# A change to a kernel

A Trainium2 kernel in Tile for eight cores. Each change is traced through the code before it is run; then its result is given, and at the end why.

## The inputs

From the reference program:

~~~python
D_MODEL = 1024
BATCH = 1
SEQ = 512
DEPTH = 1
CHUNK = 64
RET_HEADS = 8
RET_QK_DIM = 64
RET_V_DIM = 128
DSA_HEADS = 8
DSA_HEAD_DIM = 64
DSA_KV_LATENT = 128
IDX_HEADS = 8
IDX_DIM = 64
IDX_TOPK = 256
Q_BLOCK = 128
N_BUCKETS = 32
MAX_DISTANCE = 128
N_GROUPS = 4
EXPERTS_PER_GROUP = 4
N_EXPERTS = N_GROUPS * EXPERTS_PER_GROUP
EXPERT_FF = 256
EXPERT_TOPK = 2
MOE_BLOCK = 4096
ROPE_BASE = 10000.0
NORM_EPS = 1e-6
GN_EPS = 1e-5
IN_SPLITS = (RET_HEADS * RET_QK_DIM, RET_HEADS * RET_QK_DIM, RET_HEADS * RET_V_DIM, RET_HEADS * RET_V_DIM,
             DSA_HEADS * DSA_HEAD_DIM, DSA_KV_LATENT, IDX_HEADS * IDX_DIM, IDX_DIM, IDX_HEADS)
D_IN = sum(IN_SPLITS)
kernel_name = "chunk_causal_retention_dsa_hmoe_block"
_drawn_inputs = setup_float32
def setup_float32(seed: int = 0) -> dict:
    key = jax.random.key(0)
    ks = jax.random.split(key, 24)
    f = jnp.float32
    L, D = DEPTH, D_MODEL
    RV = RET_HEADS * RET_V_DIM
    DV = DSA_HEADS * DSA_HEAD_DIM
    def nrm(k, shape, scale):
        return jax.random.normal(k, shape, f) * scale
    def gain(k, shape):
        return 1.0 + 0.05 * jax.random.normal(k, shape, f)
    return {
        "x": nrm(ks[0], (BATCH, SEQ, D), 1.0),
        "c": nrm(ks[1], (BATCH, D), 1.0),
        "w_ada": nrm(ks[2], (L, D, 6 * D), 0.5 * D ** -0.5),
        "b_ada": nrm(ks[3], (L, 6 * D), 0.01),
        "norm_mix_g": gain(ks[4], (L, D)),
        "w_in": nrm(ks[5], (L, D, D_IN), D ** -0.5),
        "ret_gn_g": gain(ks[6], (L, RV)),
        "dsa_kv_norm_g": gain(ks[7], (L, DSA_KV_LATENT)),
        "w_dsa_kv_up": nrm(ks[8], (L, DSA_KV_LATENT, 2 * DSA_HEAD_DIM), DSA_KV_LATENT ** -0.5),
        "rel_bias": nrm(ks[9], (N_BUCKETS, DSA_HEADS), 0.5),
        "w_ret_out": nrm(ks[10], (L, RV, D), RV ** -0.5),
        "w_dsa_out": nrm(ks[11], (L, DV, D), DV ** -0.5),
        "w_gate": nrm(ks[12], (L, D, 2 * D), D ** -0.5),
        "b_gate": nrm(ks[13], (L, 2 * D), 0.01),
        "w_o": nrm(ks[14], (L, D, D), D ** -0.5),
        "norm_ffn_g": gain(ks[15], (L, D)),
        "w_group_router": nrm(ks[16], (L, D, N_GROUPS), D ** -0.5),
        "b_group_router": nrm(ks[17], (L, N_GROUPS), 0.01),
        "w_expert_router": nrm(ks[18], (L, D, N_EXPERTS), D ** -0.5),
        "b_expert_router": nrm(ks[19], (L, N_EXPERTS), 0.01),
        "w_exp_gate": nrm(ks[20], (L, N_EXPERTS, D, EXPERT_FF), D ** -0.5),
        "w_exp_up": nrm(ks[21], (L, N_EXPERTS, D, EXPERT_FF), D ** -0.5),
        "w_exp_down": nrm(ks[22], (L, N_EXPERTS, EXPERT_FF, D), EXPERT_FF ** -0.5),
        "norm_final_g": gain(ks[23], (D,)),
    }
def setup_float32(seed=0):
    import zlib
    import numpy as np
    out = dict(_drawn_inputs(seed))
    spreads = {}
    factors = {'b_ada': 4.94,
     'norm_mix_g': 3.725,
     'ret_gn_g': 8.0,
     'dsa_kv_norm_g': 8.0,
     'rel_bias': 4.734,
     'b_gate': 8.0,
     'norm_ffn_g': 3.402,
     'b_group_router': 8.0,
     'b_expert_router': 35.953}
    for name, (base, spread) in spreads.items():
        noise = np.random.default_rng([zlib.crc32(name.encode()), seed]).standard_normal(out[name].shape)
        drawn = base * np.exp(spread * noise) if base else spread * noise
        out[name] = __import__('jax').numpy.asarray(drawn.astype(out[name].dtype))
    for name, factor in factors.items():
        out[name] = (out[name] * factor).astype(out[name].dtype)
    return out
def setup_inputs():
    return {k: jnp.asarray(v).astype(jnp.bfloat16) for k, v in setup_float32(0).items()}
~~~

## The kernel

This version passes the check below. Parts that the changes do not touch are left out, as marked.

~~~python
import math
import ml_dtypes
import numpy as np
import concourse.bass as bass
from concourse import mybir
AF = mybir.ActivationFunctionType
ALU = mybir.AluOpType
AX = mybir.AxisListType
BF = mybir.dt.bfloat16
F16 = mybir.dt.float16
F32 = mybir.dt.float32
I16 = mybir.dt.int16
ALL = [list(range(8))]
RING = ("core_a", "core_b", "hbm")
NEG = -30000.0
NBIAS = 584
ROUNDS = 4
LEVELS = 5 ** ROUNDS
def input_shard_spec():
    return {
        "c": (None, RING),
        "w_ada": (None, RING, None),
        "w_gate": (None, None, RING),
        "b_gate": (None, RING),
        "ret_gn_g": (None, RING),
        "w_exp_gate": (None, RING, None, None),
        "w_exp_up": (None, RING, None, None),
        "w_exp_down": (None, RING, None, None),
    }
def _rel_bucket(rel):
    n = np.abs(rel)
    nf = np.maximum(n, 1).astype(np.float32)
    large = 8 + (np.log(nf / np.float32(8)) / np.float32(math.log(128 / 8)) * np.float32(8)).astype(np.int32)
    large = np.minimum(large, 15)
    return (rel > 0).astype(np.int32) * 16 + np.where(n < 8, n, large)
def _tables():
# ... lines 37 to 39 left out
    E = np.zeros((128, 4, 128))
# ... lines 41 to 43 left out
    for par in range(2):
# ... lines 45 to 56 left out
    for par in range(2):
# ... lines 58 to 74 left out
    t["cos"] = np.tile(np.cos(ang), (4, 1))
    t["sin"] = np.tile(np.sin(ang), (4, 1))
# ... lines 77 to 85 left out
    t["iota"] = np.tile(np.arange(8), (128, 1))
# ... lines 87 to 116 left out
SHARE = dict(
    rl="C8", wa2="C8", w2="C8", ys="D8", wvgg="D8", wa1="G4", hfg="I4", wA="E20", wo="E20", wdo="B8",
    P="G4", hid="G4", sl="H4", PT="I4", hb="I4", sd="H4",
    hf="f2a", u32="f2a", mixa="f2a", hgf="f2b", xn="f2b", mixb="f2b", junk="f2c", vf="f2c", vm="f2d", xoT="f2g", Ef="f2e", gb="f2e",
)
def kernel(tc, ins, outs):
    nc = tc.nc
    V, S, G, T, SP = nc.vector, nc.scalar, nc.gpsimd, nc.tensor, nc.sync
# ... lines 125 to 132 left out
    scr = nc.dram_tensor("bias_scr", [8, NBIAS], BF)
# ... lines 134 to 136 left out
    wada = ins["w_ada"].rearrange("l p d -> (l p) d")
    win = ins["w_in"].rearrange("l (k p) d -> p (l k) d", p=128)
    from contextlib import ExitStack
    with ExitStack() as es:
        sb = es.enter_context(tc.sbuf_pool(name="sb", bufs=1))
        pp = es.enter_context(tc.psum_pool(name="pp", bufs=4))
        def st(shape, dt, name):
            return sb.tile(shape, dt, name=name, tag=SHARE.get(name, name))
        def ps(shape, name, dt=F32, tag="ps"):
            return pp.tile(shape, dt, name=name, tag=tag)
        m1 = st([128, 16], F32, "m1"); m1g = st([128, 8, 16], F32, "m1g")
        m2 = st([128, 32], F32, "m2"); m2g = st([128, 8, 32], F32, "m2g")
        ikx = st([128, 64], F32, "ikx"); ikg = st([128, 8, 64], F32, "ikg")
        lax = st([128, 64], F16, "lax"); lag = st([128, 8, 64], F16, "lag")
        uo = st([128, 2, 8, 64], F16, "uo"); uG = st([128, 8, 8, 64], F16, "uG")
        rt_s = st([128, 8, 64], F16, "rt_s"); rt_r = st([128, 8, 64], F16, "rt_r")
        gt_s = st([128, 8, 2, 64], F16, "gt_s"); gt_r = st([128, 8, 2, 64], F16, "gt_r")
        u2 = [st([128, 4, 64], BF, f"u2{i}") for i in range(2)]; ug = [st([128, 8, 4, 64], BF, f"ug{i}") for i in range(2)]
        gT = st([16, 64], F16, "gT"); gTg = st([16, 8, 64], F16, "gTg")
        yr = [st([128, 8, 4, 64], BF, f"yr{i}") for i in range(2)]
        os_ = st([64, 1024], BF, "os_"); og = nc.dram_tensor("og_dram", [64, 8, 1024], BF)
        cc = es.enter_context(tc.collective(
            replica_groups=ALL,
            shared_outs=[t[:] for t in (m1g, m2g, ikg, lag, uG, rt_r, gt_r, ug[0], ug[1], gTg, yr[0], yr[1])] + [og[:, :, :]],
            sems=13))
        sems = list(cc.sems)
        def gather(dst, src, i):
            inc = cc.remote_dma_broadcast_einops(dst, src, remote_sem=sems[i], repeat="R p f -> S p R f")
            cc.wait_inc(sems[i], inc, acquire=[dst])
        def a2a(dst, src, i):
            inc = cc.remote_dma_broadcast_einops(dst, src, remote_sem=sems[i], rearrange="R p S f -> S p R f")
            cc.wait_inc(sems[i], inc, acquire=[dst])
        def gate(ap):
            G.memset(ap, 0.0)
        es.enter_context(tc.manual_schedule())
        identb = st([128, 128], BF, "identb")
# ... lines 173 to 184 left out
        for a, b in ((0, 768), (768, 1408), (1408, 2048)):
            SP.dma_start(wa1[:, a:b], wada[:, a:b])
        pid = SP.partition_id()
        xo = st([64, 1024], BF, "xo")
        SP.dma_start(xo[:], x2.rearrange("(j c i) d -> c j i d", j=8, c=8)[bass.ds(pid, 1)].rearrange("o j i d -> (o j) i d"))
        wA = st([128, 8, 1224], BF, "wA")
        wdq, wdkv, wiq, wik, wiw = wA[:, :, 0:512], wA[:, :, 512:640], wA[:, :, 640:1152], wA[:, :, 1152:1216], wA[:, :, 1216:1224]
        for k in range(8):
            SP.dma_start(wA[:, k, 512:], win[:, k, 3584:4296])
        Ef = st([64, 512], F32, "Ef")
        SP.dma_start(Ef[:], ef_d[:, :])
        blob = st([128, blob_np.shape[1]], F16, "blob")
# ... lines 197 to 199 left out
        def C(nm_):
            a, n = cols[nm_]
            return blob[:, a:a + n]
# ... lines 203 to 205 left out
        SP.dma_start(relb[:], ins["rel_bias"][:, :])
        hot = st([32, NBIAS], BF, "hot")
        SP.dma_start(hot[:], hot_d[bass.ds(pid, 1)].rearrange("o b m -> b (o m)"))
        wkv = st([128, 128], BF, "wkv")
        SP.dma_start(wkv[:], ins["w_dsa_kv_up"].rearrange("l p d -> p (l d)"))
        wqk = st([128, 8, 2, 64], BF, "wqk")
        for s in range(2):
            SP.dma_start(wqk[:, :, s], win[:, :, s * 512:(s + 1) * 512].rearrange("p k (c d) -> p k c d", c=8)[:, :, bass.ds(pid, 1), :].rearrange("p k o d -> p k (o d)"))
        iqbd = st([128, 4, 2, 4, 16], F32, "iqbd")
        dqbd = st([128, 4, 2, 4, 16], F16, "dqbd")
        wsel = st([128, 4, 4, 2, 16], F32, "wsel")
        mhalf = st([128, 8], F32, "mhalf")
        V.memset(mhalf[:], -0.5)
        V.memset(iqbd[:], 0.0)
        V.memset(dqbd[:], 0.0)
        V.memset(wsel[:], 0.0)
        onesf = st([128, 128], F32, "onesf")
        V.memset(onesf[:], 1.0)
        lo = st([128, 1], F32, "lo")
        V.memset(lo[:], 0.0)
        wps = ps([128, 256], "wps", tag="lg")
        def heat(n):
            for _ in range(n):
                T.matmul(wps[:], warm[:, 0:128], warm[:], start=True, stop=True)
        heat(5)
        cps = ps([128, 1], "cps")
        T.matmul(cps[:], crow[:], oneb[:], start=True, stop=True)
        heat(4)
        cth = st([128, 1], F32, "cth"); scT = st([128, 2], F16, "scT"); scF = st([128, 1], F32, "scF"); cT = st([128, 1], F32, "cT")
        S.activation(cth[:], cps[:], AF.Tanh, scale=0.5)
        V.tensor_scalar(cT[:], cps[:], 0.5, None, op0=ALU.mult)
        V.scalar_tensor_tensor(scF[:], cth[:], 1.0, cT[:], op0=ALU.add, op1=ALU.mult)
        V.tensor_copy(scT[:, 0:1], scF[:])
        V.tensor_tensor(scT[:, 1:2], scF[:], scT[:, 0:1], op=ALU.subtract)
        mps = ps([128, 16, 2], "mps")
        for m in range(16):
            T.matmul(mps[:, m], wa1[:, m * 128:(m + 1) * 128], scT[:], start=True, stop=True)
        V.tensor_reduce(m1[:], mps[:], axis=AX.X, op=ALU.add)
        gather(m1g[:], m1[:], 0)
        junk = st([128, 1024], BF, "junk")
        ss = st([64, 3], F32, "ss"); msx = st([64, 1], F32, "msx"); rstd = st([64, 1], F32, "rstd")
        S.activation(junk[0:64, 0:512], xo[:, 0:512], AF.Square, accum_out=ss[:, 0:1])
        V.scalar_tensor_tensor(junk[0:64, 512:], xo[:, 512:], 1.0, xo[:, 512:], op0=ALU.mult, op1=ALU.mult, accum_out=ss[:, 1:2])
        G.tensor_tensor(ss[:, 2:3], ss[:, 0:1], ss[:, 1:2], op=ALU.add)
# ... lines 250 to 265 left out
        vT = st([128, 96], F32, "vT")
        V.tensor_copy(vT[:], vps[:])
        ident = st([128, 128], F16, "ident")
# ... lines 269 to 294 left out
        for a in range(2):
            for k in range(8):
                T.matmul(ikp[:], wikw[:, k].rearrange("p a b -> p (a b)"), uo[:, a, k], start=(a == 0 and k == 0), stop=(a == 1 and k == 7))
        S.copy(ikx[:], ikp[:])
        gather(ikg[:], ikx[:], 1)
        gather(uG[:].rearrange("p r k q -> p r (k q)"), uo[:, 0].rearrange("p k q -> p (k q)"), 2)
        gate(blob[0:1, nc2:nc2 + 2])
        def loadw(dst, src, nk, wid):
            for k in range(0, nk, 2):
                SP.dma_start(dst[:, k, 0:704], src[:, k, 0:704])
                SP.dma_start(dst[:, k + 1, 0:704], src[:, k + 1, 0:704])
                SP.dma_start(dst[:, k:k + 2, 704:wid], src[:, k:k + 2, 704:wid])
        wvgg = st([128, 8, 4, 128], BF, "wvgg")
        wvg = wvgg[:, :, 0:2]
        wg = wvgg[:, :, 2:4].rearrange("p k a b -> p k (a b)")
        SP.dma_start(blob[:, nc2:nc3], blob_d[:, nc2:nc3])
        for s in (1, 0):
            SP.dma_start(wvg[:, :, s], win[:, :, 1024 + s * 1024:2048 + s * 1024].rearrange("p k (c d) -> p k c d", c=8)[:, :, bass.ds(pid, 1), :].rearrange("p k o d -> p k (o d)"))
            if s:
                SP.dma_start(blob[:, nc3:], blob_d[:, nc3:])
        for k in range(0, 8, 2):
            SP.dma_start(wA[:, k:k + 2, 0:512], win[:, k:k + 2, 3072:3584])
        dec = st([128, 512], F16, "dec")
        SP.dma_start(dec[:], dec_d[bass.ds(pid, 1)].rearrange("o p f -> p (o f)"))
        for a, b in ((0, 3), (3, 6), (6, 8)):
            SP.dma_start(wg[:, a:b], ins["w_gate"].rearrange("l (k p) d -> p (l k) d", p=128)[:, a:b])
        ikf = ikg[:].rearrange("p c (j i) -> p j c i", j=8)
        iwp = ps([64, 8], "iwp")
        for a in range(2):
            for k in range(8):
                T.matmul(iwp[:], uo[:, a, k], wiw[:, k], start=(a == 0 and k == 0), stop=(a == 1 and k == 7))
        iw = st([64, 8], F32, "iw")
        V.tensor_copy(iw[:], iwp[:])
        qp = ps([128, 4, 4, 16], "iqp")
        for m in range(4):
            for a in range(2):
                for k in range(8):
                    T.matmul(qp[:, m].rearrange("p a b -> p (a b)"), wiq[:, k, m * 128:(m + 1) * 128], uo[:, a, k], start=(a == 0 and k == 0), stop=(a == 1 and k == 7))
            if m % 2:
                for par in range(2):
                    pr = slice(par * 64, par * 64 + 64)
                    S.copy(iqbd[pr, :, par, m - 1:m + 1], qp[pr, m - 1:m + 1].rearrange("p m t q -> p t m q"))
        wx = ps([128, 4, 8], "wx")
        for t in range(1, 4):
            T.matmul(wx[:, t], Ef[:, t * 128:(t + 1) * 128], iw[:], start=True, stop=True)
        kvp = ps([64, 128], "kvp")
        for k in range(8):
            T.matmul(kvp[:], uo[:, 0, k], wdkv[:, k], start=(k == 0), stop=(k == 7))
        kss = st([64, 1], F32, "kss"); kms = st([64, 1], F32, "kms"); krs = st([64, 1], F32, "krs"); jk2 = st([64, 128], BF, "jk2")
        S.activation(jk2[:], kvp[:], AF.Square, accum_out=kss[:])
        G.tensor_scalar(kms[:], kss[:], 1.0 / 128, 1e-6, op0=ALU.mult, op1=ALU.add)
        G.tensor_tensor(krs[:], kms[:], mhalf[0:64, 0:1], op=ALU.pow)
        lat = st([64, 128], F16, "lat")
        wxm = st([128, 3, 8], F32, "wxm")
        V.tensor_tensor(wxm[:], wx[:, 1:4], C("hm").unsqueeze(1).to_broadcast([128, 3, 8]), op=ALU.mult)
        wcol = st([128, 3], F32, "wcol")
# ... lines 351 to 355 left out
        def spm(t):
            W = 128 * (t + 1)
            sp_ = ps([128, W], f"sp{t}", tag="lg")
            T.matmul(sp_[:], iqbd[:, t].rearrange("p a b c -> p (a b c)"), ikf[:, 0:2 * (t + 1)], start=True, stop=True)
            if t % 2:
                S.activation(rl[:, t, :W], sp_[:], AF.Relu)
            else:
                V.tensor_scalar(rl[:, t, :W], sp_[:], 0.0, None, op0=ALU.max)
        def scm(t):
            W = 128 * (t + 1)
            T.matmul(scp[:, :W], wsel[:, t].rearrange("p a b c -> p (a b c)"), rl[:, t, :W], start=(t == 3), stop=(t == 1))
        spm(3)
        spm(2)
        S.activation(lat[:], kvp[:], AF.Copy, scale=krs[:])
        scm(3)
        spm(1)
        scm(2)
        ltp = ps([128, 64], "ltp", F16)
        T.transpose(ltp[:], lat[:], ident[0:64, 0:64])
        S.activation(lax[:], ltp[:], AF.Copy, scale=vT[:, 83:84])
        gather(lag[:], lax[:], 3)
        scm(1)
        mn = st([128, 1], F32, "mn"); mx = st([128, 1], F32, "mx"); rng = st([128, 1], F32, "rng"); rsc = st([128, 1], F32, "rsc")
        V.tensor_reduce(mn[:], scp[:], axis=AX.X, op=ALU.min)
        V.tensor_reduce(mx[:], scp[:], axis=AX.X, op=ALU.max)
        V.tensor_tensor(rng[:], mx[:], mn[:], op=ALU.subtract)
# ... lines 382 to 418 left out
        V.tensor_scalar(chi[:, 0:1], chi[:, 0:1], 7.0, None, op0=ALU.min)
        V.scalar_tensor_tensor(j8[:], C("iota"), chi[:, 0:1], t8[:], op0=ALU.is_equal, op1=ALU.mult, accum_out=th[:])
        msk = st([128, 512], F16, "msk")
        V.tensor_scalar(msk[:], vf[:], th[:], NEG, op0=ALU.is_lt, op1=ALU.mult)
        E = C("Em")
        def uk(k):
            return uG[:, :, k]
        bgh = st([128, 2], F32, "bgh")
        G.tensor_scalar(bgh[:], vT[:, 80:82], 0.5, None, op0=ALU.mult)
        gnh = st([128, 1], F32, "gnh")
        G.tensor_scalar(gnh[:], vT[:, 82:83], 0.5, None, op0=ALU.mult)
        wk2 = st([128, 2, 64], BF, "wk2"); wv2 = st([128, 2, 64], BF, "wv2")
        G.tensor_copy(wk2[:], wkv[:, 0:64].unsqueeze(1).to_broadcast([128, 2, 64]))
        G.tensor_copy(wv2[:], wkv[:, 64:128].unsqueeze(1).to_broadcast([128, 2, 64]))
        qkp = ps([128, 512], "qkp", tag="lg")
        for k in range(8):
            T.matmul(qkp[:], wqk[:, k].rearrange("p a b -> p (a b)"), uk(k), start=(k == 0), stop=(k == 7))
        qkr = st([128, 512], F16, "qkr")
        S.copy(qkr[:].rearrange("p (j c i) -> p j c i", j=8, c=8), qkp[:].rearrange("p (c j i) -> p j c i", j=8, c=8))
        qc = st([128, 512], F16, "qc"); qs = st([128, 512], F16, "qs")
        G.tensor_tensor(qc[:], qkr[:], C("cos"), op=ALU.mult)
        G.tensor_tensor(qs[:], qkr[:], C("sin"), op=ALU.mult)
        ubs = st([8, NBIAS], BF, "ubs")
        for a, b in ((0, 512), (512, NBIAS)):
            up = ps([8, b - a], f"up{a}", tag="lg")
            T.matmul(up[:], relb[:], hot[:, a:b], start=True, stop=True)
            S.copy(ubs[:, a:b], up[:])
        ush = st([128, 512], BF, "ush")
        sv = scr[:, :]
        S.dma_start(scr[:, :], ubs[:])
        for jj in range(2):
            G.dma_start(ush[64 * jj:64 * jj + 64], bass.AP(tensor=sv.tensor, offset=64 * jj, ap=[[1, 8], [NBIAS, 8], [1, 512]]))
        gp_ = ps([128, 512], "gp_", tag="lg")
        for k in range(8):
            T.matmul(gp_[:], wvg[:, k, 1], uk(k), start=(k == 0), stop=(k == 7))
        gth = st([128, 512], F16, "gth"); gf = st([128, 512], F16, "gf")
        S.activation(gth[:], gp_[:], AF.Tanh, scale=0.5)
        S.activation(gf[:], gp_[:], AF.Copy, scale=gnh[:])
        sg = st([128, 512], F16, "sg")
        G.tensor_tensor(sg[:], gth[:], gf[:], op=ALU.mult)
        G.tensor_tensor(sg[:], sg[:], gf[:], op=ALU.add)
        vp = ps([128, 512], "vp")
        for k in range(8):
            T.matmul(vp[:], wvg[:, k, 0], uk(k), start=(k == 0), stop=(k == 7))
        latT = st([128, 8, 8, 8], F16, "latT")
        S.copy(latT[:], lag[:].rearrange("p c (j i) -> p j c i", j=8))
        rvT = st([128, 512], F16, "rvT")
        S.copy(rvT[:].rearrange("p (j c i) -> p j c i", j=8, c=8), vp[:].rearrange("p (c j i) -> p j c i", j=8, c=8))
        rsm = C("rs").rearrange("p (a b) -> p a b", a=4)
        qkT = []
        for a in range(2):
            rp = ps([64, 512], f"rp{a}")
            T.matmul(rp[:], rsm[:, 2 * a], qc[:], start=True, stop=False)
            T.matmul(rp[:], rsm[:, 2 * a + 1], qs[:], start=False, stop=True)
            q_ = st([64, 512], F16, f"qkT{a}")
            S.copy(q_[:], rp[:])
            qkT.append(q_)
        latf = latT[:].rearrange("p a b c -> p (a b c)")
        qp2 = ps([128, 4, 4, 16], "dqp")
        for m in range(4):
            for k in range(8):
                T.matmul(qp2[:, m].rearrange("p a b -> p (a b)"), wdq[:, k, m * 128:(m + 1) * 128], uo[:, 0, k], start=(k == 0), stop=(k == 7))
        for par in range(2):
            pr = slice(par * 64, par * 64 + 64)
            S.mul(dqbd[pr, :, par], qp2[pr].rearrange("p m t q -> p t m q"), 0.125)
        wa2 = st([128, 4096], BF, "wa2")
        wret = st([128, 8, 1024], BF, "wret")
        loadw(wret, ins["w_ret_out"].rearrange("l (k p) d -> p (l k) d", p=128), 8, 1024)
        for a in range(0, 4096, 1024):
            SP.dma_start(wa2[:, a:a + 1024], wada[:, 2048 + a:3072 + a])
        wdo = st([128, 4, 1024], BF, "wdo")
        loadw(wdo, ins["w_dsa_out"].rearrange("l (k p) d -> p (l k) d", p=128), 4, 1024)
# ... lines 491 to 494 left out
        for t in range(4):
            W = 512 - 128 * t
            rsp = ps([128, W], f"rsp{t}")
            T.matmul(rsp[:], qkT[1][:, t * 128:(t + 1) * 128], qkT[0][:, t * 128:], start=True, stop=True)
            S.copy(sd[:, t, :W], rsp[:])
            G.tensor_tensor(sd[:, t, :W], sd[:, t, :W], dec[:, :W], op=ALU.mult)
        rvp = ps([128, 4, 128], "rvp")
        for t in range(4):
            T.matmul(rvp[:, t], rvT[:, t * 128:(t + 1) * 128], C("cen"), start=True, stop=True)
        rv = st([128, 4, 128], F16, "rv")
        S.copy(rv[:], rvp[:])
        dkp = ps([128, 512], "dkp")
        T.matmul(dkp[:], wk2[:].rearrange("p a b -> p (a b)"), latf, start=True, stop=True)
        dkT = st([128, 512], F16, "dkT")
        S.copy(dkT[:], dkp[:])
        dvp = ps([128, 4, 128], "dvp")
        for t in range(4):
            T.matmul(dvp[:, t], latf[:, t * 128:(t + 1) * 128], wv2[:].rearrange("p a b -> p (a b)"), start=True, stop=True)
        v2 = st([128, 4, 128], F16, "v2")
        S.copy(v2[:], dvp[:])
        gg0 = ps([128, 8, 64], "gg0")
        for k in range(8):
            T.matmul(gg0[:], wg[:, k, 0:128], uk(k), start=(k == 0), stop=(k == 7))
        lgs = []
        for t in range(4):
            W = 128 * (t + 1)
            lg = ps([128, W], f"lg{t}", tag="lg")
            T.matmul(lg[:], dqbd[:, t].rearrange("p a b c -> p (a b c)"), dkT[:, :W], start=True, stop=False)
            T.matmul(lg[:], C("perm"), ush[:, 384 - 128 * t:384 - 128 * t + W], start=False, stop=False)
            if t == 0:
                T.matmul(lg[:], E[:, 0:128], C("neg0"), start=False, stop=True)
            lgs.append(lg)
        rop = ps([128, 4, 128], "rop")
        for m in range(4):
            for t in range(m + 1):
                T.matmul(rop[:, m], sd[:, t, (m - t) * 128:(m - t + 1) * 128], rv[:, t], start=(t == 0), stop=(t == m))
        rsum = st([128, 4], F32, "rsum"); rjk = st([128, 128], BF, "rjk"); rmu = st([128, 2, 4], F32, "rmu")
        for m in range(4):
            S.activation(rjk[:], rop[:, m], AF.Square, accum_out=rsum[:, m:m + 1])
        G.tensor_scalar(rmu[:, 0], rsum[:], 1.0 / 128, 1e-5, op0=ALU.mult, op1=ALU.add)
        G.tensor_tensor(rmu[:, 1], rmu[:, 0], mhalf[:, 0:4], op=ALU.pow)
        on = st([128, 4, 128], F16, "on")
        S.copy(on[:], rop[:])
        for t in (3, 2, 1):
            T.matmul(lgs[t][:], E[:, t * 128:(t + 1) * 128], msk[:, :128 * (t + 1)], start=False, stop=True)
        P = st([128, 4, 512], F16, "P")
        nm = st([128, 4], F32, "nm"); sm = st([128, 4], F32, "sm"); ri = st([128, 4], F32, "ri")
        dgr = st([128, 4, 128], F16, "dgr")
        PT = st([128, 4, 4, 128], F16, "PT")
# ... lines 544 to 546 left out
        def rden(t):
            V.reciprocal(ri[:, t:t + 1], sm[:, t:t + 1])
            V.tensor_scalar(dgr[:, t], ident[:], ri[:, t:t + 1], None, op0=ALU.mult)
        for t in order:
            W = 128 * (t + 1)
            V.tensor_reduce(nm[:, t:t + 1], lgs[t][:], axis=AX.X, op=ALU.max, negate=True)
            S.activation(P[:, t, :W], lgs[t][:], AF.Exp, bias=nm[:, t:t + 1], accum_out=sm[:, t:t + 1])
            if t == 1:
                rden(3)
        mps2 = ps([128, 32, 2], "mps2")
        for m in range(32):
            T.matmul(mps2[:, m], wa2[:, m * 128:(m + 1) * 128], scT[:], start=True, stop=True)
        for m in range(4):
            V.tensor_scalar(rdg[:, m], ident[:], rmu[:, 1, m:m + 1], None, op0=ALU.mult)
            if m == 1:
                rden(2)
        op_ = ps([128, 4, 2, 4, 16], "op_")
        def trp(t):
            ptp = ps([128, t + 1, 128], f"ptp{t}", tag="lg")
            for k in range(t + 1):
                T.matmul(ptp[:, k], P[:, t, k * 128:(k + 1) * 128], dgr[:, t], start=True, stop=True)
            (S.copy if t in (3, 1) else V.tensor_copy)(PT[:, t, 0:t + 1], ptp[:])
        def pv(t):
            for k in range(t + 1):
                T.matmul(op_[:, t].rearrange("p a b c -> p (a b c)"), v2[:, k], PT[:, t, k], start=(k == 0), stop=(k == t))
        trp(3)
        for m in range(4):
            T.matmul(onp[:, m * 128:(m + 1) * 128], on[:, m], rdg[:, m], start=True, stop=True)
        V.tensor_tensor(rt_s[:].rearrange("p c (j i) -> p j c i", j=8), onp[:].rearrange("p (j c i) -> p j c i", j=8, c=8),
                        sg[:].rearrange("p (c j i) -> p j c i", j=8, c=8), op=ALU.mult)
        a2a(rt_r[:], rt_s[:], 4)
        rden(1)
        rden(0)
        trp(2)
        trp(1)
        trp(0)
        S.activation(gt_s[:, :, 0], gg0[:], AF.Tanh, bias=bgh[:, 0:1], scale=0.5)
        gg1 = ps([128, 8, 64], "gg1")
        for k in range(4):
            T.matmul(gg1[:], wg[:, k, 128:256], uk(k), start=(k == 0), stop=False)
        for t in order:
            pv(t)
        for k in range(4, 8):
            T.matmul(gg1[:], wg[:, k, 128:256], uk(k), start=False, stop=(k == 7))
        odT = st([128, 4, 4, 16], F16, "odT")
        for par in range(2):
            pr = slice(par * 64, par * 64 + 64)
            S.copy(odT[pr].rearrange("p m t q -> p t m q"), op_[pr, :, par])
        S.activation(gt_s[:, :, 1], gg1[:], AF.Tanh, bias=bgh[:, 1:2], scale=0.5)
        a2a(gt_r[:].rearrange("p r m q -> p r (m q)"), gt_s[:].rearrange("p r m q -> p r (m q)"), 5)
        m2t = st([128, 32, 2], F32, "m2t")
        V.tensor_copy(m2t[:], mps2[:])
        V.tensor_tensor(m2[:], m2t[:, :, 0], m2t[:, :, 1], op=ALU.add)
        gather(m2g[:], m2[:], 6)
        yrp = ps([128, 8, 64], "yrp")
        for d in range(8):
            for k in range(8):
                T.matmul(yrp[:, d], wret[:, k, d * 128:(d + 1) * 128], rt_r[:, k], start=(k == 0), stop=(k == 7))
        ydp = ps([128, 8, 64], "ydp")
        for d in range(8):
# ... lines 607 to 634 left out
        for a in range(2):
            ks = slice(4 * a, 4 * a + 4)
            V.scalar_tensor_tensor(mixb[:, ks], gv[:, 8 + 4 * a:12 + 4 * a], 1.0, ydp[:, ks], op0=ALU.add, op1=ALU.mult)
            (V if a else G).tensor_tensor(mix[:, ks], mixa[:, ks], mixb[:, ks], op=ALU.add)
        mod2 = st([128, 4, 8], F32, "mod2")
        m2f = mod2[:].rearrange("p s k -> p (s k)")
        V.tensor_reduce(m2f, m2g[:].rearrange("p r m -> p m r"), axis=AX.X, op=ALU.add)
        V.tensor_tensor(m2f, m2f, vT[:, 48:80], op=ALU.add)
        g1h = st([128, 8], F32, "g1h")
        V.tensor_scalar(g1h[:], mod2[:, 0], 0.5, None, op0=ALU.mult)
        gs2 = st([128, 8], F32, "gs2")
        V.scalar_tensor_tensor(gs2[:], mod2[:, 2], 1.0, vT[:, 16:24], op0=ALU.add, op1=ALU.mult)
        aop = ps([128, 8, 64], "aop")
        for a in range(2):
            for d in range(8):
                for k in range(4 * a, 4 * a + 4):
                    T.matmul(aop[:, d], wo[:, k, d * 128:(d + 1) * 128], mix[:, k], start=(d == 0 and k == 0), stop=(d == 7 and k == 7))
        h = st([128, 8, 64], F32, "h")
        ht = st([128, 8, 64], F32, "ht")
        sq = st([128, 8, 64], BF, "sq")
        hg = st([128, 8, 64], F32, "hg")
        sp2 = ps([64, 1], "ssp2")
        for a in range(2):
            ks = slice(4 * a, 4 * a + 4)
            V.tensor_tensor(ht[:, ks], aop[:, ks], g1h[:, ks].unsqueeze(2).to_broadcast([128, 4, 64]), op=ALU.mult)
            V.tensor_tensor(h[:, ks], ht[:, ks], xoT[:, ks], op=ALU.add)
            S.activation(sq[:, ks], h[:, ks], AF.Square)
            for k in range(4 * a, 4 * a + 4):
                T.matmul(sp2[:], sq[:, k], C("ones")[:, 0:1], start=(k == 0), stop=(k == 7))
        V.tensor_tensor(hg[:], h[:], gs2[:].unsqueeze(2).to_broadcast([128, 8, 64]), op=ALU.mult)
        mse = st([64, 2], F32, "mse")
        S.activation(mse[:, 0:1], sp2[:], AF.Copy, bias=1e-6, scale=1.0 / 1024)
        G.tensor_tensor(mse[:, 1:2], mse[:, 0:1], mhalf[0:64, 0:1], op=ALU.pow)
        dgx = st([64, 64], F32, "dgx")
        V.tensor_scalar(dgx[:], identf[0:64, 0:64], mse[:, 1:2], None, op0=ALU.mult)
        rbx = ps([128, 64], "rbx")
        T.matmul(rbx[:], onesf[0:64, :], dgx[:], start=True, stop=True)
        u2f = st([128, 8, 64], F32, "u2f")
        for a in range(2):
            ks = slice(4 * a, 4 * a + 4)
            V.tensor_tensor(hg[:, ks], hg[:, ks], rbx[:].unsqueeze(1).to_broadcast([128, 4, 64]), op=ALU.mult)
            V.tensor_tensor(u2[a][:], hg[:, ks], mod2[:, 1, ks].unsqueeze(2).to_broadcast([128, 4, 64]), op=ALU.add)
            gather(ug[a][:].rearrange("p r k q -> p r (k q)"), u2[a][:].rearrange("p k q -> p (k q)"), 7 + 5 * a)
        V.tensor_tensor(u2f[:], hg[:], mod2[:, 1].unsqueeze(2).to_broadcast([128, 8, 64]), op=ALU.add)
        g2d = st([128, 8, 128], F16, "g2d")
        h16 = st([128, 8, 64], F16, "h16")
        wrf = st([128, 8, 20], F32, "wrf")
        G.tensor_copy(wrf[:], wrt[:])
        brf = st([1, 20], F32, "brf")
        G.tensor_copy(brf[:], brt[:])
        rp_ = ps([64, 20], "rp_")
        for k in range(8):
            T.matmul(rp_[:], u2f[:, k], wrf[:, k], start=(k == 0), stop=False)
        T.matmul(rp_[:], onesf[0:1, 0:64], brf[:], start=False, stop=True)
        gl = st([64, 20], F32, "gl")
        V.tensor_copy(gl[:], rp_[:])
        gmx = st([64, 1], F32, "gmx")
        V.tensor_reduce(gmx[:], gl[:, 0:4], axis=AX.X, op=ALU.max, negate=True)
        ge = st([64, 4], F32, "ge"); gse = st([64, 1], F32, "gse"); gpr = st([64, 1], F32, "gpr")
        S.activation(ge[:], gl[:, 0:4], AF.Exp, bias=gmx[:], accum_out=gse[:])
        gm = st([64, 4], F32, "gm")
        V.tensor_scalar(gm[:], gl[:, 0:4], gmx[:], 0.0, op0=ALU.add, op1=ALU.is_lt)
# ... lines 697 to 717 left out
        def mm(i, w, ks):
            e, f = i // 2, i % 2
            if 0 in ks:
                pabs[i, w] = ps([128, 512], f"p{w}{i}", tag="lg")
            for k in ks:
                T.matmul(pabs[i, w][:], (w1, w3)[w][:, e, k, f * 128:(f + 1) * 128], ug[k // 4][:, :, k % 4], start=(k == 0), stop=(k == 7))
# ... lines 724 to 753 left out
            yp = ps([128, 8, 64], f"yp{d}", tag="lg")
# ... lines 755 to 779 left out
~~~

## The check

Each version is built for the chip and then run in the instruction-level simulator with its race detector on. The run must end, and the outputs must be finite and agree with the reference within bounds. A version can fail by a data race, a semaphore race, a deadlock, NaN or inf, wrong values, a read of memory that it has not written, or a refusal by the build. The simulator fills memory that was never written with NaN and refuses most reads of bytes that still belong to an earlier tile. Tile gives a tile its slot at its first write; tiles of one tag take their slots in the order in which the code first writes them, while other ready work may be reordered; a deadlock over slots is found when the kernel is built.

## Change 1, to the kernel above

~~~diff
--- before.py
+++ after.py
@@ -146,6 +146,7 @@
             return pp.tile(shape, dt, name=name, tag=tag)
         m1 = st([128, 16], F32, "m1"); m1g = st([128, 8, 16], F32, "m1g")
         m2 = st([128, 32], F32, "m2"); m2g = st([128, 8, 32], F32, "m2g")
+        dq_s = st([128, 8, 64], F16, "dq_s"); dq_r = st([128, 8, 64], F16, "dq_r")
         ikx = st([128, 64], F32, "ikx"); ikg = st([128, 8, 64], F32, "ikg")
         lax = st([128, 64], F16, "lax"); lag = st([128, 8, 64], F16, "lag")
         uo = st([128, 2, 8, 64], F16, "uo"); uG = st([128, 8, 8, 64], F16, "uG")
@@ -157,8 +158,8 @@
         os_ = st([64, 1024], BF, "os_"); og = nc.dram_tensor("og_dram", [64, 8, 1024], BF)
         cc = es.enter_context(tc.collective(
             replica_groups=ALL,
-            shared_outs=[t[:] for t in (m1g, m2g, ikg, lag, uG, rt_r, gt_r, ug[0], ug[1], gTg, yr[0], yr[1])] + [og[:, :, :]],
-            sems=13))
+            shared_outs=[t[:] for t in (m1g, m2g, ikg, lag, uG, rt_r, dq_r, gt_r, ug[0], ug[1], gTg, yr[0], yr[1])] + [og[:, :, :]],
+            sems=14))
         sems = list(cc.sems)
         def gather(dst, src, i):
             inc = cc.remote_dma_broadcast_einops(dst, src, remote_sem=sems[i], repeat="R p f -> S p R f")
@@ -187,10 +188,10 @@
         pid = SP.partition_id()
         xo = st([64, 1024], BF, "xo")
         SP.dma_start(xo[:], x2.rearrange("(j c i) d -> c j i d", j=8, c=8)[bass.ds(pid, 1)].rearrange("o j i d -> (o j) i d"))
-        wA = st([128, 8, 1224], BF, "wA")
-        wdq, wdkv, wiq, wik, wiw = wA[:, :, 0:512], wA[:, :, 512:640], wA[:, :, 640:1152], wA[:, :, 1152:1216], wA[:, :, 1216:1224]
-        for k in range(8):
-            SP.dma_start(wA[:, k, 512:], win[:, k, 3584:4296])
+        wA = st([128, 8, 712], BF, "wA")
+        wdkv, wiq, wik, wiw = wA[:, :, 0:128], wA[:, :, 128:640], wA[:, :, 640:704], wA[:, :, 704:712]
+        for k in range(8):
+            SP.dma_start(wA[:, k], win[:, k, 3584:4296])
         Ef = st([64, 512], F32, "Ef")
         SP.dma_start(Ef[:], ef_d[:, :])
         blob = st([128, blob_np.shape[1]], F16, "blob")
@@ -209,6 +210,8 @@
         wkv = st([128, 128], BF, "wkv")
         SP.dma_start(wkv[:], ins["w_dsa_kv_up"].rearrange("l p d -> p (l d)"))
         wqk = st([128, 8, 2, 64], BF, "wqk")
+        wdh = st([128, 8, 2, 64], BF, "wdh")
+        SP.dma_start(wdh[:, :, 0], win[:, :, 3072:3584].rearrange("p k (c d) -> p k c d", c=8)[:, :, bass.ds(pid, 1), :].rearrange("p k o d -> p k (o d)"))
         for s in range(2):
             SP.dma_start(wqk[:, :, s], win[:, :, s * 512:(s + 1) * 512].rearrange("p k (c d) -> p k c d", c=8)[:, :, bass.ds(pid, 1), :].rearrange("p k o d -> p k (o d)"))
         iqbd = st([128, 4, 2, 4, 16], F32, "iqbd")
@@ -223,8 +226,8 @@
         V.memset(onesf[:], 1.0)
         lo = st([128, 1], F32, "lo")
         V.memset(lo[:], 0.0)
-        wps = ps([128, 256], "wps", tag="lg")
         def heat(n):
+            wps = ps([128, 256], "wps", tag="lg")
             for _ in range(n):
                 T.matmul(wps[:], warm[:, 0:128], warm[:], start=True, stop=True)
         heat(5)
@@ -312,8 +315,6 @@
             SP.dma_start(wvg[:, :, s], win[:, :, 1024 + s * 1024:2048 + s * 1024].rearrange("p k (c d) -> p k c d", c=8)[:, :, bass.ds(pid, 1), :].rearrange("p k o d -> p k (o d)"))
             if s:
                 SP.dma_start(blob[:, nc3:], blob_d[:, nc3:])
-        for k in range(0, 8, 2):
-            SP.dma_start(wA[:, k:k + 2, 0:512], win[:, k:k + 2, 3072:3584])
         dec = st([128, 512], F16, "dec")
         SP.dma_start(dec[:], dec_d[bass.ds(pid, 1)].rearrange("o p f -> p (o f)"))
         for a, b in ((0, 3), (3, 6), (6, 8)):
@@ -325,26 +326,19 @@
                 T.matmul(iwp[:], uo[:, a, k], wiw[:, k], start=(a == 0 and k == 0), stop=(a == 1 and k == 7))
         iw = st([64, 8], F32, "iw")
         V.tensor_copy(iw[:], iwp[:])
-        qp = ps([128, 4, 4, 16], "iqp")
         for m in range(4):
+            if m % 2 == 0:
+                qp = ps([128, 2, 4, 16], f"iqp{m}")
             for a in range(2):
                 for k in range(8):
-                    T.matmul(qp[:, m].rearrange("p a b -> p (a b)"), wiq[:, k, m * 128:(m + 1) * 128], uo[:, a, k], start=(a == 0 and k == 0), stop=(a == 1 and k == 7))
+                    T.matmul(qp[:, m % 2].rearrange("p a b -> p (a b)"), wiq[:, k, m * 128:(m + 1) * 128], uo[:, a, k], start=(a == 0 and k == 0), stop=(a == 1 and k == 7))
             if m % 2:
                 for par in range(2):
                     pr = slice(par * 64, par * 64 + 64)
-                    S.copy(iqbd[pr, :, par, m - 1:m + 1], qp[pr, m - 1:m + 1].rearrange("p m t q -> p t m q"))
+                    S.copy(iqbd[pr, :, par, m - 1:m + 1], qp[pr].rearrange("p m t q -> p t m q"))
         wx = ps([128, 4, 8], "wx")
         for t in range(1, 4):
             T.matmul(wx[:, t], Ef[:, t * 128:(t + 1) * 128], iw[:], start=True, stop=True)
-        kvp = ps([64, 128], "kvp")
-        for k in range(8):
-            T.matmul(kvp[:], uo[:, 0, k], wdkv[:, k], start=(k == 0), stop=(k == 7))
-        kss = st([64, 1], F32, "kss"); kms = st([64, 1], F32, "kms"); krs = st([64, 1], F32, "krs"); jk2 = st([64, 128], BF, "jk2")
-        S.activation(jk2[:], kvp[:], AF.Square, accum_out=kss[:])
-        G.tensor_scalar(kms[:], kss[:], 1.0 / 128, 1e-6, op0=ALU.mult, op1=ALU.add)
-        G.tensor_tensor(krs[:], kms[:], mhalf[0:64, 0:1], op=ALU.pow)
-        lat = st([64, 128], F16, "lat")
         wxm = st([128, 3, 8], F32, "wxm")
         V.tensor_tensor(wxm[:], wx[:, 1:4], C("hm").unsqueeze(1).to_broadcast([128, 3, 8]), op=ALU.mult)
         wcol = st([128, 3], F32, "wcol")
@@ -366,15 +360,19 @@
             T.matmul(scp[:, :W], wsel[:, t].rearrange("p a b c -> p (a b c)"), rl[:, t, :W], start=(t == 3), stop=(t == 1))
         spm(3)
         spm(2)
-        S.activation(lat[:], kvp[:], AF.Copy, scale=krs[:])
         scm(3)
         spm(1)
         scm(2)
-        ltp = ps([128, 64], "ltp", F16)
-        T.transpose(ltp[:], lat[:], ident[0:64, 0:64])
-        S.activation(lax[:], ltp[:], AF.Copy, scale=vT[:, 83:84])
-        gather(lag[:], lax[:], 3)
         scm(1)
+        kvp = ps([64, 128], "kvp")
+        for k in range(8):
+            T.matmul(kvp[:], uo[:, 0, k], wdkv[:, k], start=(k == 0), stop=(k == 7))
+        kss = st([64, 1], F32, "kss"); kms = st([64, 1], F32, "kms"); krs = st([64, 1], F32, "krs"); jk2 = st([64, 128], BF, "jk2")
+        S.activation(jk2[:], kvp[:], AF.Square, accum_out=kss[:])
+        G.tensor_scalar(kms[:], kss[:], 1.0 / 128, 1e-6, op0=ALU.mult, op1=ALU.add)
+        G.tensor_tensor(krs[:], kms[:], mhalf[0:64, 0:1], op=ALU.pow)
+        lat = st([64, 128], F16, "lat")
+        S.activation(lat[:], kvp[:], AF.Copy, scale=krs[:])
         mn = st([128, 1], F32, "mn"); mx = st([128, 1], F32, "mx"); rng = st([128, 1], F32, "rng"); rsc = st([128, 1], F32, "rsc")
         V.tensor_reduce(mn[:], scp[:], axis=AX.X, op=ALU.min)
         V.tensor_reduce(mx[:], scp[:], axis=AX.X, op=ALU.max)
@@ -425,6 +423,7 @@
             return uG[:, :, k]
         bgh = st([128, 2], F32, "bgh")
         G.tensor_scalar(bgh[:], vT[:, 80:82], 0.5, None, op0=ALU.mult)
+        G.tensor_copy(wdh[:, :, 1], wdh[:, :, 0])
         gnh = st([128, 1], F32, "gnh")
         G.tensor_scalar(gnh[:], vT[:, 82:83], 0.5, None, op0=ALU.mult)
         wk2 = st([128, 2, 64], BF, "wk2"); wv2 = st([128, 2, 64], BF, "wv2")
@@ -433,11 +432,20 @@
         qkp = ps([128, 512], "qkp", tag="lg")
         for k in range(8):
             T.matmul(qkp[:], wqk[:, k].rearrange("p a b -> p (a b)"), uk(k), start=(k == 0), stop=(k == 7))
+        ltp = ps([128, 64], "ltp", F16)
+        T.transpose(ltp[:], lat[:], ident[0:64, 0:64])
+        S.activation(lax[:], ltp[:], AF.Copy, scale=vT[:, 83:84])
+        gather(lag[:], lax[:], 3)
+        dqp = ps([128, 512], "dqp", tag="lg")
+        for k in range(8):
+            T.matmul(dqp[:], wdh[:, k].rearrange("p a b -> p (a b)"), uk(k), start=(k == 0), stop=(k == 7))
         qkr = st([128, 512], F16, "qkr")
         S.copy(qkr[:].rearrange("p (j c i) -> p j c i", j=8, c=8), qkp[:].rearrange("p (c j i) -> p j c i", j=8, c=8))
+        S.mul(dq_s[:].rearrange("p c q -> p (c q)"), dqp[:], 0.125)
         qc = st([128, 512], F16, "qc"); qs = st([128, 512], F16, "qs")
         G.tensor_tensor(qc[:], qkr[:], C("cos"), op=ALU.mult)
         G.tensor_tensor(qs[:], qkr[:], C("sin"), op=ALU.mult)
+        a2a(dq_r[:], dq_s[:], 13)
         ubs = st([8, NBIAS], BF, "ubs")
         for a, b in ((0, 512), (512, NBIAS)):
             up = ps([8, b - a], f"up{a}", tag="lg")
@@ -445,9 +453,7 @@
             S.copy(ubs[:, a:b], up[:])
         ush = st([128, 512], BF, "ush")
         sv = scr[:, :]
-        S.dma_start(scr[:, :], ubs[:])
-        for jj in range(2):
-            G.dma_start(ush[64 * jj:64 * jj + 64], bass.AP(tensor=sv.tensor, offset=64 * jj, ap=[[1, 8], [NBIAS, 8], [1, 512]]))
+        G.dma_start(scr[:, :], ubs[:])
         gp_ = ps([128, 512], "gp_", tag="lg")
         for k in range(8):
             T.matmul(gp_[:], wvg[:, k, 1], uk(k), start=(k == 0), stop=(k == 7))
@@ -457,6 +463,8 @@
         sg = st([128, 512], F16, "sg")
         G.tensor_tensor(sg[:], gth[:], gf[:], op=ALU.mult)
         G.tensor_tensor(sg[:], sg[:], gf[:], op=ALU.add)
+        for jj in range(2):
+            G.dma_start(ush[64 * jj:64 * jj + 64], bass.AP(tensor=sv.tensor, offset=64 * jj, ap=[[1, 8], [NBIAS, 8], [1, 512]]))
         vp = ps([128, 512], "vp")
         for k in range(8):
             T.matmul(vp[:], wvg[:, k, 0], uk(k), start=(k == 0), stop=(k == 7))
@@ -474,13 +482,6 @@
             S.copy(q_[:], rp[:])
             qkT.append(q_)
         latf = latT[:].rearrange("p a b c -> p (a b c)")
-        qp2 = ps([128, 4, 4, 16], "dqp")
-        for m in range(4):
-            for k in range(8):
-                T.matmul(qp2[:, m].rearrange("p a b -> p (a b)"), wdq[:, k, m * 128:(m + 1) * 128], uo[:, 0, k], start=(k == 0), stop=(k == 7))
-        for par in range(2):
-            pr = slice(par * 64, par * 64 + 64)
-            S.mul(dqbd[pr, :, par], qp2[pr].rearrange("p m t q -> p t m q"), 0.125)
         wa2 = st([128, 4096], BF, "wa2")
         wret = st([128, 8, 1024], BF, "wret")
         loadw(wret, ins["w_ret_out"].rearrange("l (k p) d -> p (l k) d", p=128), 8, 1024)
@@ -498,6 +499,9 @@
             T.matmul(rsp[:], qkT[1][:, t * 128:(t + 1) * 128], qkT[0][:, t * 128:], start=True, stop=True)
             S.copy(sd[:, t, :W], rsp[:])
             G.tensor_tensor(sd[:, t, :W], sd[:, t, :W], dec[:, :W], op=ALU.mult)
+        for par in range(2):
+            pr = slice(par * 64, par * 64 + 64)
+            S.copy(dqbd[pr, :, par], dq_r[pr].rearrange("p (m a) (t q) -> p a t m q", a=2, t=4)[:, par])
         rvp = ps([128, 4, 128], "rvp")
         for t in range(4):
             T.matmul(rvp[:, t], rvT[:, t * 128:(t + 1) * 128], C("cen"), start=True, stop=True)
@@ -512,9 +516,6 @@
             T.matmul(dvp[:, t], latf[:, t * 128:(t + 1) * 128], wv2[:].rearrange("p a b -> p (a b)"), start=True, stop=True)
         v2 = st([128, 4, 128], F16, "v2")
         S.copy(v2[:], dvp[:])
-        gg0 = ps([128, 8, 64], "gg0")
-        for k in range(8):
-            T.matmul(gg0[:], wg[:, k, 0:128], uk(k), start=(k == 0), stop=(k == 7))
         lgs = []
         for t in range(4):
             W = 128 * (t + 1)
@@ -524,19 +525,15 @@
             if t == 0:
                 T.matmul(lg[:], E[:, 0:128], C("neg0"), start=False, stop=True)
             lgs.append(lg)
+        for t in (3, 2, 1):
+            T.matmul(lgs[t][:], E[:, t * 128:(t + 1) * 128], msk[:, :128 * (t + 1)], start=False, stop=True)
         rop = ps([128, 4, 128], "rop")
         for m in range(4):
             for t in range(m + 1):
                 T.matmul(rop[:, m], sd[:, t, (m - t) * 128:(m - t + 1) * 128], rv[:, t], start=(t == 0), stop=(t == m))
-        rsum = st([128, 4], F32, "rsum"); rjk = st([128, 128], BF, "rjk"); rmu = st([128, 2, 4], F32, "rmu")
-        for m in range(4):
-            S.activation(rjk[:], rop[:, m], AF.Square, accum_out=rsum[:, m:m + 1])
-        G.tensor_scalar(rmu[:, 0], rsum[:], 1.0 / 128, 1e-5, op0=ALU.mult, op1=ALU.add)
-        G.tensor_tensor(rmu[:, 1], rmu[:, 0], mhalf[:, 0:4], op=ALU.pow)
-        on = st([128, 4, 128], F16, "on")
-        S.copy(on[:], rop[:])
-        for t in (3, 2, 1):
-            T.matmul(lgs[t][:], E[:, t * 128:(t + 1) * 128], msk[:, :128 * (t + 1)], start=False, stop=True)
+        gg0 = ps([128, 8, 64], "gg0")
+        for k in range(8):
+            T.matmul(gg0[:], wg[:, k, 0:128], uk(k), start=(k == 0), stop=(k == 7))
         P = st([128, 4, 512], F16, "P")
         nm = st([128, 4], F32, "nm"); sm = st([128, 4], F32, "sm"); ri = st([128, 4], F32, "ri")
         dgr = st([128, 4, 128], F16, "dgr")
@@ -553,9 +550,13 @@
             S.activation(P[:, t, :W], lgs[t][:], AF.Exp, bias=nm[:, t:t + 1], accum_out=sm[:, t:t + 1])
             if t == 1:
                 rden(3)
-        mps2 = ps([128, 32, 2], "mps2")
-        for m in range(32):
-            T.matmul(mps2[:, m], wa2[:, m * 128:(m + 1) * 128], scT[:], start=True, stop=True)
+        rsum = st([128, 4], F32, "rsum"); rjk = st([128, 128], BF, "rjk"); rmu = st([128, 2, 4], F32, "rmu")
+        for m in range(4):
+            S.activation(rjk[:], rop[:, m], AF.Square, accum_out=rsum[:, m:m + 1])
+        G.tensor_scalar(rmu[:, 0], rsum[:], 1.0 / 128, 1e-5, op0=ALU.mult, op1=ALU.add)
+        G.tensor_tensor(rmu[:, 1], rmu[:, 0], mhalf[:, 0:4], op=ALU.pow)
+        on = st([128, 4, 128], F16, "on")
+        S.copy(on[:], rop[:])
         for m in range(4):
             V.tensor_scalar(rdg[:, m], ident[:], rmu[:, 1, m:m + 1], None, op0=ALU.mult)
             if m == 1:
@@ -588,6 +589,9 @@
             pv(t)
         for k in range(4, 8):
             T.matmul(gg1[:], wg[:, k, 128:256], uk(k), start=False, stop=(k == 7))
+        mps2 = ps([128, 32, 2], "mps2")
+        for m in range(32):
+            T.matmul(mps2[:, m], wa2[:, m * 128:(m + 1) * 128], scT[:], start=True, stop=True)
         odT = st([128, 4, 4, 16], F16, "odT")
         for par in range(2):
             pr = slice(par * 64, par * 64 + 64)
@@ -649,6 +653,7 @@
             for d in range(8):
                 for k in range(4 * a, 4 * a + 4):
                     T.matmul(aop[:, d], wo[:, k, d * 128:(d + 1) * 128], mix[:, k], start=(d == 0 and k == 0), stop=(d == 7 and k == 7))
+        heat(8)
         h = st([128, 8, 64], F32, "h")
         ht = st([128, 8, 64], F32, "ht")
         sq = st([128, 8, 64], BF, "sq")
@@ -662,6 +667,7 @@
             for k in range(4 * a, 4 * a + 4):
                 T.matmul(sp2[:], sq[:, k], C("ones")[:, 0:1], start=(k == 0), stop=(k == 7))
         V.tensor_tensor(hg[:], h[:], gs2[:].unsqueeze(2).to_broadcast([128, 8, 64]), op=ALU.mult)
+        heat(7)
         mse = st([64, 2], F32, "mse")
         S.activation(mse[:, 0:1], sp2[:], AF.Copy, bias=1e-6, scale=1.0 / 1024)
         G.tensor_tensor(mse[:, 1:2], mse[:, 0:1], mhalf[0:64, 0:1], op=ALU.pow)
@@ -678,6 +684,7 @@
         V.tensor_tensor(u2f[:], hg[:], mod2[:, 1].unsqueeze(2).to_broadcast([128, 8, 64]), op=ALU.add)
         g2d = st([128, 8, 128], F16, "g2d")
         h16 = st([128, 8, 64], F16, "h16")
+        heat(14)
         wrf = st([128, 8, 20], F32, "wrf")
         G.tensor_copy(wrf[:], wrt[:])
         brf = st([1, 20], F32, "brf")
~~~

### Trace

1. Hunks in the diff's order.
 - New `dq_s`, `dq_r` [128,8,64] F16, own tags. `dq_r` joins `shared_outs`; `sems` 13 to 14.
 - `wA` 1224 to 712 columns, views shifted, `wdq` gone (tag E20, shared with `wo`).
 - New `wdh` [128,8,2,64] BF, half 0 loaded on SP.
 - `wps` is made inside `heat` (tag lg).
 - The late load into `wA[..., 0:512]` is removed.
 - `iqp` becomes `iqp0`, `iqp2` (tag ps).
 - `kvp` to `lat` move after `scm(1)`; `ltp`, `lax`, gather 3 move after `qkp`.
 - `wdh` half 1 by a G copy; `dqp` (lg), `S.mul` into `dq_s`, `a2a` on index 13.
 - The `scr` write goes from S to G; the `ush` loads move after `sg`.
 - `qp2` is removed; `dqbd` is filled from `dq_r`.
 - `gg0`, mask matmuls, `rsum`..`on` and `mps2` move; `heat(8)`, `heat(7)`, `heat(14)` are added.

2. Collective. Indices used in printed lines: 0..6, then `7 + 5 * a` gives 7 and 12, and now 13. The list has 14 entries, so 13 is the last. Does anything else increment it? Only `a2a(dq_r[:], dq_s[:], 13)`, once. `dq_r` has its own tag, so no earlier local access can collide with a peer's write. Uses of 8 to 11 are in left-out lines.

3. `wA` views. Column starts from IN_SPLITS: 512+512+1024+1024 = 3072 for the DSA queries, 3584 for kv, 3712 for index queries, 4224 for index key, 4288 for index weights, end 4296. Minus 3584: 0, 128, 640, 704, 712. The new slices match. `wA[:, k]` has 712 columns against 712 loaded. `wikw` is built in left-out lines; the names `wik` and `wiw` survive.

4. E20 size: `wA` falls from 8*1224*2 = 19584 to 11392 bytes; `wo`, whose `wo[:, k, d*128...]` implies 8*1024*2 = 16384, now sets the slot. Growth is 1024+1024+2048 = 4096 less 3200, about 0.9 KiB per partition. The total cannot be formed from the printed lines.

5. Index queries. m=0 makes `iqp0`, m=1 writes its half 1 and two S copies read `qp[pr]` into `m-1:m+1` = 0:2. m=2 makes `iqp2`, m=3 copies into 2:4. Each `qp[:, m % 2]` group of 16 matmuls completes before the next starts, so the bank-wide clearing of bits by a start loses nothing: the Trainium skill's PSUM page states that only bits are cleared and that bytes the matmul doesn't write keep their old data. The copied layout is the former one.

6. Is the new DSA query path the same value? `dqp[p, r*64+q]` = sum over k of `wdh[:,k]` with `uk(k)`, whose free order is (r, q). `wdh[:, :, 0]` takes head `pid`; the G copy duplicates it, so partitions 0-63 and 64-127 hold the same head. `dq_s[p, c, q]` after "R p S f -> S p R f" gives `dq_r[p, head, q]` for the core's own 64 queries. The rearrangement "p (m a) (t q) -> p a t m q" with a=par picks head 2m+par. For par=1, m=2, t=3: head 5, queries 48..63, into `dqbd[64:128, 3, 1, 2]`. Formerly block m=2 of `wdq`, columns 256..383, put head 5 on partitions 64..127: same place. The factor 0.125 is applied once, in `S.mul`. `uG` was gathered from `uo[:, 0]`, the former operand.

7. Who writes each new read first? `wdh` half 0 by SP, half 1 by G before `dqp`; `dq_s` whole by `S.mul`; `dq_r` by eight peers, covered by `acquire=[dst]`; the zeros of `dqbd` by the V memset. The S copy reads three free dimensions from SBUF, dim 0 alone choosing partitions. The G copy touches SBUF only. All are legal.

8. The moved latent chain. PE after `scm(1)`: `kvp`; S: Square with `kss`; G: `kms`, `krs`; S: `lat`. PE then needs `lat` for `ltp`, after `qkp`. S reaches `lat` before `qkr`, and G reaches `krs` before the `wdh` copy, so no engine waits on something behind itself. `latT` reads `lag` after gather 3, still earlier in code. `vT`, `ident` and `mhalf` are written far before.

9. Slots of tag ps, four. iwp, iqp0, iqp2, wx fill them; `scp` (its tile call is left out) takes one freed by `V.tensor_copy(iw...)`; `kvp` one freed by the S copies; `ltp` the next. Later: rop, gg0, onp, gg1. `op_` is fifth and needs rop, freed by `S.copy(on[:], rop[:])`, which precedes onp's matmuls since those read `on`. `mps2` is sixth and can take onp, freed by the V product; gg0 is freed by the Tanh into `gt_s[:, :, 0]`, and ahead of that on S are exps, squares and the PT copies, all fed by PE work issued before `mps2`. `yrp` can take gg0, freed by that Tanh; `ydp` can take `op_`, freed by the S copies into `odT`, whose PE writes are already issued. No cycle.

10. Slots of tag lg. qkp, dqp, up0, up512, then `gp_` waits for qkp's S copy; S ahead of it has only `lax`, fed by `ltp`, issued between qkp and dqp. lg0..lg3 then need four slots, all drained by S copies of earlier tiles. Each `wps` has only PE writers, so it is released when its own matmuls end. In the old form one `wps` covered both printed calls; a fresh tile per call keeps no slot held. `warm` has no SHARE entry, so its bytes stay its own if it is made by `st` (its making is left out).

11. The bias bounce. `G.dma_start(scr[:, :], ubs[:])` is followed on the same queue by two reads of `scr`. The Trainium skill's DMA page says one queue does not order a read after an earlier write; a completion wait is needed. Is one made? Dependencies are taken from accesses, and a DMA's completion belongs to a DMA processor, not to G; G has not observed that tick, so a wait is due before the reads. No printed line shows it explicitly; the same access pair carried the order across S and G before. Last element read: 64+7+7*584+511 = 4670, below 4672. This stays the least certain point.

12. Mask matmuls now precede `rop`. They wait on `msk`, which V writes before any V work that depends on these lg tiles. The four groups sit in four lg banks and `rop` in a ps bank, so open groups do not share bits. Each lg[t], t>0, closes with its single stop.

13. `mps2` later: `wa2` (tag C8) is held longer, so `w2` waits for it. PE's route to `mps2` needs `wg`, `PT`, `v2`, loaded or made earlier; no printed SP load behind `w2` feeds it. The m2 chain on V follows `mps2` in code. The `rdg` operations need `rmu`, from S squares after the exps, whose `nm` V has already produced: no cycle.

14. Weighing: no certain fault is found. The riskiest new access is the same-queue `scr` write and read, closed by dependency tracking on completion; next is the S copy from `dq_r`, closed by `cc.wait_inc(sems[i], inc, acquire=[dst])`. Space growth under 1 KiB and left-out slot users remain as residue. The forecast is a pass.

Verdict before the run: it passes the check (chance of passing: 77 in 100).

### Result

The version passed the check.

## Why change 1 passed

A near version read memory that it had not written, or went out of bounds:

~~~text
concourse.bass_interp.WorkerFailure: Worker process crashed during simulation: 1 (exit code 1), 2 (exit code 1), 3 (exit code 1), 4 (exit code 1), 6 (exit code 1), 7 (exit code 1)
Worker 1 raised RuntimeError: Attempt to read data for sbuf tensor dq_s_104 (id: 10) accessed memory that's uninitialized
(The other workers' errors are in this exception's `raised`, and on stderr.)
~~~

From that version to this one:

~~~diff
--- before.py
+++ after.py
@@ -442,9 +442,9 @@
         qkr = st([128, 512], F16, "qkr")
         S.copy(qkr[:].rearrange("p (j c i) -> p j c i", j=8, c=8), qkp[:].rearrange("p (c j i) -> p j c i", j=8, c=8))
+        S.mul(dq_s[:].rearrange("p c q -> p (c q)"), dqp[:], 0.125)
         qc = st([128, 512], F16, "qc"); qs = st([128, 512], F16, "qs")
         G.tensor_tensor(qc[:], qkr[:], C("cos"), op=ALU.mult)
         G.tensor_tensor(qs[:], qkr[:], C("sin"), op=ALU.mult)
         a2a(dq_r[:], dq_s[:], 13)
-        S.mul(dq_s[:].rearrange("p c q -> p (c q)"), dqp[:], 0.125)
         ubs = st([8, NBIAS], BF, "ubs")
         for a, b in ((0, 512), (512, NBIAS)):
~~~

The place where this change could most easily have broken is the new exchange of DSA queries. `dq_s` is a new buffer with one writer, `S.mul(dq_s[:].rearrange("p c q -> p (c q)"), dqp[:], 0.125)`, and one reader, `a2a(dq_r[:], dq_s[:], 13)`. Tile orders a read after the writes that the code has already made. Here the multiply stands above the `a2a`, so the send waits for all 512 columns of `dq_s`.

The near version differs only in that the multiply stands below the `a2a`. The send then has no earlier writer to wait for, and the later multiply counts as a write after that read. Its run stopped with "Attempt to read data for sbuf tensor dq_s_104 (id: 10) accessed memory that's uninitialized", which names that buffer.

On the receiving side, `cc.wait_inc(sems[i], inc, acquire=[dst])` executes nothing and holds no engine; it makes this core's later reads of `dq_r`, the two `S.copy` into `dqbd`, wait for the announced count. Those copies stand below the `a2a`. The order of write and send on `dq_s` is read from the lines that differ and from the message; the run shown does not test the receiving side.

On a chip. No chip run of this version is shown, and a pass in the simulator leaves that open.

The trace in hindsight. The forecast was right. Step 7 decided it: "`dq_s` whole by `S.mul`", with step 14 naming `acquire=[dst]` for the receiving side. Step 7 did not say that the multiply stands above the `a2a`, the one order on which the near version fails.

Recounted and right: the `wA` offsets 0, 128, 640, 704, 712, the growth of 896 bytes, head 5 at `dqbd[64:128, 3, 1, 2]`, and 4670 below 4672.

Step 10 has a false part: "lg0..lg3 then need four slots, all drained by S copies of earlier tiles". By the printed lines the four lg tiles before them are `dqp`, `up0`, `up512` and `gp_`; only `up0` and `up512` are drained by `S.copy`, while `dqp` is drained by `S.mul` and `gp_` by two `S.activation` calls. All of these are S instructions that stand earlier in the code, so the step's conclusion is unaffected.

Step 11's doubt about `scr` is settled for the simulator only. Steps 4, 9 and 10 rested partly on left-out lines.

To carry over. When a change adds a send buffer to an all-to-all under Tile, check that its full write stands above the send in the code, and that each read of the received buffer stands below the declared wait that acquires it.
